# A change to a kernel

A Trainium2 kernel in raw Bass. Each change is traced through the code before it is run; then its result is given, and at the end why.

## The inputs

From the reference program:

~~~python
D_MODEL = 1024
BATCH = 1
SEQ = 1024
DEPTH = 1
ATTN_HEADS = 8
ATTN_KV_HEADS = 2
ATTN_HEAD_DIM = 64
WINDOW = 128
ATTN_BLOCK = 128
NUM_BUCKETS = 32
MAX_DISTANCE = 128
GLA_HEADS = 4
GLA_DK = 64
GLA_DV = 128
GLA_GATE_RANK = 16
GLA_GATE_NORM = 16.0
GLA_CHUNK = 64
D_FF = 4 * D_MODEL
EPS = 1e-6
N_MOD = 6
ATTN_Q = ATTN_HEADS * ATTN_HEAD_DIM
ATTN_KV = ATTN_KV_HEADS * ATTN_HEAD_DIM
GLA_K = GLA_HEADS * GLA_DK
GLA_V = GLA_HEADS * GLA_DV
SPLIT_SIZES = (ATTN_Q, ATTN_KV, ATTN_KV, GLA_K, GLA_K, GLA_V, GLA_V, GLA_GATE_RANK)
SPLIT_POINTS = tuple(int(s) for s in np.cumsum(SPLIT_SIZES)[:-1])
D_IN = int(sum(SPLIT_SIZES))
D_MIX = ATTN_Q + GLA_V
kernel_name = "hybrid_swa_gla_adaln_layer"
_drawn_inputs = setup_inputs
def setup_inputs(seed: int = 0) -> dict:
    key = jax.random.key(seed)
    ks = jax.random.split(key, 14)
    nrm = jax.random.normal
    f32 = jnp.float32
    return {
        "x": nrm(ks[0], (BATCH, SEQ, D_MODEL), f32),
        "c": nrm(ks[1], (BATCH, D_MODEL), f32),
        "w_ada": nrm(ks[2], (DEPTH, D_MODEL, N_MOD * D_MODEL), f32) * (0.5 * D_MODEL ** -0.5),
        "b_ada": nrm(ks[3], (DEPTH, N_MOD * D_MODEL), f32) * 0.01,
        "w_in": nrm(ks[4], (DEPTH, D_MODEL, D_IN), f32) * D_MODEL ** -0.5,
        "w_gate_up": nrm(ks[5], (DEPTH, GLA_GATE_RANK, GLA_K), f32) * GLA_GATE_RANK ** -0.5,
        "b_gate": nrm(ks[6], (DEPTH, GLA_K), f32) * 0.1,
        "gla_norm_g": 1.0 + 0.01 * nrm(ks[7], (DEPTH, GLA_DV), f32),
        "attn_sinks": nrm(ks[8], (DEPTH, ATTN_HEADS), f32) * 0.5,
        "rel_bias": nrm(ks[9], (NUM_BUCKETS, ATTN_HEADS), f32) * 0.5,
        "w_out": nrm(ks[10], (DEPTH, D_MIX, D_MODEL), f32) * D_MIX ** -0.5,
        "w_mlp_in": nrm(ks[11], (DEPTH, D_MODEL, D_FF), f32) * D_MODEL ** -0.5,
        "w_mlp_out": nrm(ks[12], (DEPTH, D_FF, D_MODEL), f32) * D_FF ** -0.5,
        "final_norm_g": 1.0 + 0.01 * nrm(ks[13], (D_MODEL,), f32),
    }
def setup_inputs(seed=0):
    import zlib
    import numpy as np
    out = dict(_drawn_inputs(seed))
    spreads = {}
    factors = {'b_ada': 3.586,
     'b_gate': 7.848,
     'gla_norm_g': 8.0,
     'attn_sinks': 8.0,
     'rel_bias': 3.143,
     'final_norm_g': 5.525}
    for name, (base, spread) in spreads.items():
        noise = np.random.default_rng([zlib.crc32(name.encode()), seed]).standard_normal(out[name].shape)
        drawn = base * np.exp(spread * noise) if base else spread * noise
        out[name] = __import__('jax').numpy.asarray(drawn.astype(out[name].dtype))
    for name, factor in factors.items():
        out[name] = (out[name] * factor).astype(out[name].dtype)
    return out
~~~

## The kernel

This version passes the check below. Parts that the changes do not touch are left out, as marked.

~~~python
import numpy as np
import concourse.bass as bass
from concourse import mybir
from concourse.alu_op_type import AluOpType as ALU
F32 = mybir.dt.float32
F32R = mybir.dt.float32r
I32 = mybir.dt.int32
ACT = mybir.ActivationFunctionType
AX = mybir.AxisListType
ds = bass.ds
P = 128
D = 1024
T = 1024
KT = D // P
NT = T // P
HALF = 512
# ... lines 17 to 27 left out
FF = 4096
# ... lines 29 to 47 left out
NU = FF // 512
NP = 7
# ... lines 50 to 54 left out
UP_P1, UP_P2, UP_P5, UP_P6, UP_P7, UP_P4, UP_P3 = range(NP)
HID_11, HID_12, HID_S1, HID_S2, HID_S3, HID_22, HID_S4 = range(NP)
NQ = 4
NS = NP * NQ
# ... lines 59 to 62 left out
DN_P1, DN_P2, DN_P6, DN_P5, DN_P7, DN_P4, DN_P3 = range(NP)
# ... lines 64 to 95 left out
def build(nc, x, c, w_ada, b_ada, w_in, w_gate_up, b_gate, gla_norm_g, attn_sinks, rel_bias,
          w_out, w_mlp_in, w_mlp_out, final_norm_g, identity, reversal, bucket_onehot, chunk_causal, out):
# ... lines 98 to 103 left out
    w_down_d = w_mlp_out[0].rearrange("(j q k p) n -> j q p k n", j=2, q=NQ, p=P)
    x1_rows = nc.dram_tensor("x1_rows", [T, D], F32, kind="Internal").ap().rearrange("(t p) d -> p t d", p=P)
    hid = nc.dram_tensor("hidden_forms", [NP, 2 * NU, P, HALF], F32, kind="Internal").ap()
# ... lines 107 to 113 left out
    ada_w_first = at(0, "ada_w_first", [2 * KT, D])
    x_in = at(64, "x_in", [NT, D])
    x_nrm = at(96, "x_nrm", [NT, D])
# ... lines 117 to 124 left out
    x1_nrm = (at(64, "x1_nrm0", [NT // 2, D]), at(0, "x1_nrm1", [NT // 2, D]))
    sq_junk = at(112, "sq_junk", [NT // 2, D])
# ... lines 127 to 144 left out
    dn_c = at(32, "dn_11_t2", [NQ, 4, HALF])
    dn_a = at(130, "dn_12_t1", [NQ, 4, HALF])
    dn_b = at(178, "dn_22_t3", [NQ, 4, HALF])
    dn_ring = (at(64, "dn_ring0", [4, HALF]), at(72, "dn_ring1", [4, HALF]))
    out_11, out_u2 = at(16, "out_11", [4, HALF]), at(24, "out_u2", [4, HALF])
    out_u3, out_21 = at(178, "out_u3", [4, HALF]), at(186, "out_21", [4, HALF])
    fin_junk = at(32, "fin_junk", [NT, D])
    gain = at(210, "gain", [D])
    x1 = at(130, "x1", [NT, D])
    ada_w = at(130, "ada_w", [4, D])
# ... lines 155 to 160 left out
    ada_acc = at(146, "ada_acc", [2, D])
    cum = at(146, "cum", [2, T])
    bias = at(146, "bias", [HEADS, 2 * P])
    ada_b = at(154, "ada_b", [D])
# ... lines 165 to 178 left out
    gate1 = at(210, "gate1", [D])
    gate2 = at(214, "gate2", [D])
# ... lines 181 to 207 left out
    s_x = [sem(f"x_landed{i}") for i in range(NT)]
    s_ada_first = [sem(f"ada_first_landed{i}") for i in range(KT)]
    s_zeros = sem("mask_and_state_zeros")
    s_sink = sem("sinks_landed")
    s_ident = sem("identity_landed")
    s_b_rows, s_b_full, s_b_col = sem("b_rows_landed"), sem("b_col_full"), sem("b_col_ready")
    s_ada_w = [sem(f"ada_w_landed{i}") for i in range(4)]
    s_ada_b = sem("ada_b_landed")
    s_z_raw = sem("z_raw_landed")
    s_raw = [sem("raw_landed0"), sem("raw_landed1")]
    s_c_exp, s_ada_used, s_ada_sum, s_ada_full, s_gate_full, s_gate_copied, s_ada_col = (
        sem(n) for n in ("c_exp", "ada_used", "ada_summed", "ada_full", "gate_full", "gate_copied", "ada_col"))
    s_gated, s_hi, s_lo = (sem(n) for n in ("raw_gated", "slot_hi", "slot_lo"))
    s_full, s_free = sem("psum_full"), sem("psum_free")
    s_sq, s_var, s_root, s_rms = (sem(n) for n in ("squares", "variance", "root", "rms"))
    s_nrm = [sem("normed0"), sem("normed1")]
    s_set = sem("memsets")
    s_bias_full, s_bias_read = sem("bias_turned"), sem("bias_read")
    s_rows_full, s_rows, s_rows_out, s_bias = (
        sem(n) for n in ("bias_rows_full", "bias_rows_copied", "bias_rows_written", "bias_landed"))
    s_act = sem("act_stage")
    s_zhi, s_zlo = sem("z_hi_done"), sem("z_lo_done")
    s_gate_v, s_gate_s = sem("gates_by_vector"), sem("gates_by_scalar")
    s_g_copy, s_sg_sum, s_sigmoid = sem("g_out_copied"), sem("silu_summed"), sem("sigmoid_ready")
    s_sg_e, s_sg, s_sg_full = sem("silu_exp"), sem("silu_ready"), sem("g_out_full")
    s_sc_full, s_sc_free, s_nm, s_exp, s_pn = (
        sem(n) for n in ("scores_full", "scores_read", "neg_max", "exps", "probs_ready"))
    s_pt_full, s_pt_2, s_pt_3 = sem("probs_t_full"), sem("probs_t_bank2_read"), sem("probs_t_bank3_read")
    s_oa_full, s_oa_hi, s_oa_lo = sem("attn_out_full"), sem("attn_out_hi"), sem("attn_out_lo")
    s_at_full, s_at = sem("gla_a_full"), sem("gla_a_masked")
    s_ks_full, s_ks = sem("gla_ks_full"), sem("gla_ks_copied")
    s_ds_full, s_st_b, s_st_a = sem("gla_ds_full"), sem("state_b_ready"), sem("state_a_ready")
    s_go_full, s_gsq, s_gvar, s_grt, s_og = (
        sem(n) for n in ("gla_o_full", "gla_squares", "gla_variance", "gla_root", "gla_out_ready"))
    s_gt_full, s_gt_hi, s_gt_lo = sem("gla_out_t_full"), sem("gla_out_t_hi"), sem("gla_out_t_lo")
    s_x1 = [sem("x1_landed0"), sem("x1_landed1")]
    s_vg_rows, s_o_rows = sem("vg_first_rows_read"), sem("out_slot_read")
    s_x1_out = [sem(f"x1_kept{i}") for i in range(2)]
    s_turn, s_aff_s, s_aff_v = sem("h_turned"), sem("h_by_scalar"), sem("h_by_vector")
    s_hhi, s_hlo, s_hsum = sem("h_form_hi"), sem("h_form_lo"), sem("h_form_sum")
    s_whi, s_wlo, s_wsum = sem("up_form_hi"), sem("up_form_lo"), sem("up_form_sum")
    s_prod = sem("up_product")
    s_p1, s_u2, s_u3, s_c21 = sem("up_p1_read"), sem("up_u2_read"), sem("up_u3_read"), sem("up_c21_read")
    s_c11, s_c22, s_c12 = sem("up_c11"), sem("up_c22"), sem("up_c12")
    s_hid = {n: sem(f"hidden_{n}") for n in (HID_11, HID_S3, HID_22, HID_12)}
    s_hid_sum = sem("hidden_sums")
# ... lines 254 to 260 stand in the diff
    s_d11, s_d22, s_dx1 = sem("down_c11"), sem("down_c22"), sem("down_x1")
    s_gfin = sem("final_gain_landed")
# ... lines 263 to 268 stand in the diff
    rows_sb = gate2[0:HEADS, 512:512 + 384]
    gain_col = vec(1)
# ... lines 271 to 276 stand in the diff
                raw_u[:, 1, 0:4, :], raw_u[:, 1, 4:8, :], raw_u[:, 0, 4:8, :])[f % NP]
    def down_form(n):
        p, q = n // NQ, n % NQ
        if p in (DN_P1, DN_P6):
            return dn_c[:, q, :, :]
        if p == DN_P5:
            return dn_a[:, q, :, :]
        if p == DN_P7:
            return dn_b[:, q, :, :]
        return dn_ring[q % 2][:, :, :]
    block = nc.Block()
    with block:
        @block.sync
        def _(sp):
            sp.dma_start(c_in, c[0].rearrange("(p k) -> p k", k=KT)).then_inc(s_c, 16)
            def ada_first(part):
                for j in range(KT // 2):
                    sp.dma_start(ada_w_first[:, part * KT + 2 * j:part * KT + 2 * j + 2, :],
                                 w_ada_d[:, 2 * j:2 * j + 2, part * D:(part + 1) * D])\
                        .then_inc(s_ada_first[part * KT // 2 + j], 16)
            def fill(s, par, sources):
                if not isinstance(s, int) or s >= 2:
                    sp.wait_ge(s_lo, s - 1)
                for dst, src in sources(par):
                    sp.dma_start(dst, src).then_inc(s_raw[par], 16)
            def raw_k(par):
                return raw[:, par, :].rearrange("p (k c) -> p k c", k=KT)
            def q_columns(s):
                return lambda par: [(raw_k(par)[:, :, m * P + g * DH:m * P + g * DH + DH],
                                     w_in_d[:, :, Q0 + g * 256 + (2 * s + m) * DH:Q0 + g * 256 + (2 * s + m) * DH + DH])
                                    for m in range(2) for g in range(2)]
            def columns(w, c0, width=256):
                return lambda par: [(raw_k(par)[:, 2 * j:2 * j + 2, :], w[:, 2 * j:2 * j + 2, ds(c0, width)])
                                    for j in range(4)]
            def wide_rows(c0, part):
                return lambda par: [(raw[:, par, j * HALF:(j + 1) * HALF], w_in_d[:, 4 * part + j, c0:c0 + HALF])
                                    for j in range(4)]
            ada_first(0)
            sp.dma_start(b_rows, b_ada[0].rearrange("(k p) -> k p", p=P)).then_inc(s_b_rows, 16)
            sp.dma_start(ident[:, :], identity).then_inc(s_ident, 16)
            sp.dma_start(onehot_sb, bucket_onehot).then_inc(s_small, 16)
            sp.dma_start(rel_ext[0:BUCKETS, :], rel_bias).then_inc(s_small, 16)
            fill(0, 0, columns(w_in_d, QG0))
            ada_first(1)
            for t in range(NT):
                sp.dma_start(x_in[:, t, :], x_d[:, t, :]).then_inc(s_x[t], 16)
# ... lines 323 to 325 left out
            sp.dma_start(sinks, attn_sinks[0:1, :].broadcast_to([P, HEADS])).then_inc(s_sink, 16)
# ... lines 327 to 352 left out
            def residual(*tiles):
                for t in tiles:
                    sp.dma_start(x1[:, t, :], x_d[:, t, :]).then_inc(s_x1[t // 4], 16)
            sp.wait_ge(s_sc_free, 4 * NT)
            residual(4, 5)
            sp.wait_ge(s_pt_full, 4 * NT)
            residual(1, 2)
            sp.wait_ge(s_oa_full, NT)
            fill(SLOT_O + 1, (SLOT_O + 1) % 2, out_rows(0, 1))
            sp.wait_ge(s_og, NT)
            residual(0, 3)
            sp.wait_ge(s_gt_lo, NT)
            residual(6, 7)
            fill(SLOT_O + 2, SLOT_O % 2, out_rows(HALF, 0))
            fill(SLOT_O + 3, (SLOT_O + 3) % 2, out_rows(HALF, 1))
            def up_load(u):
                for i in range(2):
                    for j in range(2):
                        cols = i * (FF // 2) + u * 256
                        sp.dma_start(up_raw[u % 2][:, i, 4 * j:4 * j + 4, :],
                                     w_up_d[:, 4 * j:4 * j + 4, cols:cols + 256]).then_inc(s_raw[u % 2], 16)
            def hid_store(form, u):
                sp.dma_start(hid[form, 2 * u:2 * u + 2].rearrange("m p c -> p m c"), hid_sb[form][:, :, :])\
                    .then_inc(s_hid_out[form], 16)
            sp.wait_ge(s_lo, SLOT_O + 4)
            up_load(0)
            for t in range(NT):
                sp.wait_ge(s_free, G_O + 8 + t + 1)
                sp.dma_start(x1_rows[:, t, :], x1[:, t, :]).then_inc(s_x1_out[t // 4], 16)
            sp.wait_ge(s_hlo, 2 * NP)
            up_load(1)
            def hid_sums_store(u):
                for i, form in enumerate((HID_S1, HID_S3, HID_S2, HID_S4)):
                    sp.wait_ge(s_hid_sum, 4 * u + i + 1)
                    hid_store(form, u)
            def hid_store_ready(form, u):
                sp.wait_ge(s_hid[form], u + 1)
                hid_store(form, u)
            def dn_h_load(n):
                p, q = n // NQ, n % NQ
                sp.wait_ge(s_hid_out[DOWN_HID[p]], 16 * (2 * q + 2))
                if n >= 2:
                    sp.wait_ge(s_dlo, 2 * (n - 2) + 1)
                for j in range(2):
# ... lines 397 to 413 stand in the diff
                hid_store_ready(HID_11, u)
                if u + 2 < NU:
                    sp.wait_ge(s_wlo, NP * (u + 1))
                    up_load(u + 2)
# ... lines 418 to 459 stand in the diff
            sp.wait_ge(s_out, 16 * NT)
        @block.gpsimd
        def _(pool):
            pool.memset(ones[:, :], 1.0).then_inc(s_set, 1)
            pool.wait_ge(s_set, 1)
            pool.memset(rel_ext[BUCKETS:BUCKETS + 1, :], LOWEST).then_inc(s_set, 1)
            for part in range(2, 6):
                if part in gate_rows:
                    if part == 5:
                        pool.wait_ge(s_ada_sum, 1)
                    pool.dma_start(ada_b[0:1, :], b_ada[0:1, part * D:(part + 1) * D]).then_inc(s_ada_b, 16)
                if part == 2:
                    pool.wait_ge(s_x[NT - 1], 16)
                for k in range(KT):
                    j = (part - 2) * KT + k
                    if j >= 4:
                        pool.wait_ge(s_ada_used, 2 * KT + j - 3)
                    pool.dma_start(ada_w[:, j % 4, :], w_ada_d[:, k, part * D:(part + 1) * D])\
                        .then_inc(s_ada_w[j % 4], 16)
                if part == 2:
                    pool.wait_ge(s_rows, 1)
                    pool.dma_start(bias_rows.ap(), rows_sb).then_inc(s_rows_out, 16)
            pool.wait_ge(s_ada_used, 6 * KT)
            pool.dma_start(w_gate[0:RANK, :], w_gate_up[0]).then_inc(s_wg, 16)
            with nc.allow_non_contiguous_dma(reason="128 gains, one a partition"):
                pool.dma_start(gain_col, gla_norm_g[0].rearrange("(p a) -> p a", a=1)).then_inc(s_gn, 16)
            pool.wait_ge(s_gate_v, 10)
            pool.memset(a_mask[:, :, :], 0.0).then_inc(s_zeros, 1)
            pool.memset(state_a[:, :, :], 0.0).then_inc(s_zeros, 1)
            pool.memset(prob[:, :, 0:P], LOWEST).then_inc(s_zeros, 1)
            for n in range(NT):
                pool.wait_ge(s_g_copy, n + 1)
                pool.tensor_scalar(g_low[:, :], g_copy[:, :], -1.0, 0.0, ALU.mult, ALU.max).then_inc(s_pool, 1)
                pool.wait_ge(s_pool, n + 1)
                pool.wait_ge(s_sg_e, n + 1)
# ... lines 495 to 500 stand in the diff
                return act_lo if part else act_hi
            def wsl(part, par):
                return (w_lo if part else w_hi)[:, par, :]
            def stationary_half(par, half, g, turned=None):
                for m in range(2):
                    if not isinstance(g, int) or g + m >= 4:
                        pe.wait_ge(s_free, g + m - 3)
                    n = 0
                    for k in range(KT):
                        if turned is not None and m == 0:
                            pe.wait_ge(s_free, turned + k)
                        for a, b in ((0, 0), (0, 1), (1, 0)):
                            w = wsl(a, par)[:, k * 256 + m * P:k * 256 + m * P + P]
                            mm = pe.matmul(bank[2 * half + m][:, :], w,
                                           act(b)[:, k, half * HALF:half * HALF + HALF],
                                           start=(n == 0), stop=(n == 3 * KT - 1))
                            n += 1
                    mm.then_inc(s_full, 1)
            def stationary_weights(s, par, g):
                pe.wait_ge(s_lo, s + 1)
                for half in range(2):
                    stationary_half(par, half, g + 2 * half)
            def moving_weights(s, par, g, tiles, stat, kt, width, split_last=False):
                pe.wait_ge(s_lo, s + 1)
                for i, t in enumerate(tiles):
                    if split_last and t == 2:
                        pe.wait_ge(s_oa_lo, NT)
                    if split_last and t == NT - 1:
                        pe.wait_ge(s_gt_lo, NT)
                    if not isinstance(g, int) or g + i >= 4:
                        pe.wait_ge(s_free, g + i - 3)
                    n = 0
                    for k in range(kt):
                        for a, b in ((0, 0), (0, 1), (1, 0)):
                            mm = pe.matmul(bank[i % 4][:, 0:width], stat(a, k, t),
                                           wsl(b, par)[:, k * width:(k + 1) * width],
                                           start=(n == 0), stop=(n == 3 * kt - 1))
                            n += 1
                    mm.then_inc(s_full, 1)
            def tok_act(a, k, t):
                return act(a)[:, k, t * P:(t + 1) * P]
            def ada(part):
# ... lines 543 to 606 left out
            pe.wait_ge(s_wg, 16)
# ... lines 608 to 621 left out
            def wide_pass(s, t, b, part, last):
# ... lines 623 to 628 left out
                if last is not None:
                    mm.then_inc(last, 1)
            for quad in range(2):
                for part in range(2):
                    pe.wait_ge(s_lo, SLOT_T + part + 1)
                    for t in range(4 * quad, 4 * quad + 4):
                        if part == 0:
                            pe.wait_ge(s_free, G_T + t - 3)
                        last = s_full if part == 1 else (s_vg_rows if t == NT - 1 else None)
                        wide_pass(SLOT_T + part, t, bank[t % 4][:, :], part, last)
# ... lines 639 to 778 left out
            def turn(half, tiles):
                pe.wait_ge(s_nrm[half], 2)
                for k in tiles:
# ... lines 782 to 802 left out
            def up_product(u, i, m):
                f = NP * u + i
# ... lines 805 to 827 left out
                elif i == UP_P4:
# ... lines 829 to 840 left out
                mm.then_inc(s_prod, 1)
            for u in range(NU):
                for i in range(NP):
# ... lines 844 to 847 left out
            def down_matmuls(n, k, t, first, last):
                b = bank[DOWN_BANKS[n // NQ][t]][:, :]
                i = 0
                for x, y in ((0, 0), (0, 1), (1, 0)):
                    mm = pe.matmul(b, (hid_hi, hid_lo)[x][n % 2][:, k, t * P:(t + 1) * P],
                                   (dn_hi, dn_lo)[y][n % 2][:, k, :], start=(first and i == 0), stop=(last and i == 2),
                                   skip_group_check=True)
                    i += 1
                if last:
                    mm.then_inc(s_dfull, 1)
                return mm
            def bank_ready(p, t):
                if p == DN_P1:
                    if t < 2:
                        pe.wait_ge(s_c11, 2 * NU - 1 + t)
                elif p == DN_P2:
                    if t < 2:
                        pe.wait_ge(s_c12, 2 * NU - 1 + t)
                    else:
                        pe.wait_ge(s_c21, 2 * NU)
                elif p == DN_P6:
                    pe.wait_ge(s_dp1, t + 1)
                elif p == DN_P5:
                    pe.wait_ge(s_d11, t + 1)
                elif p == DN_P7:
                    pe.wait_ge(s_du2, t + 1)
                elif p == DN_P4:
# ... lines 875 to 877 left out
            for n in range(NS - 1):
                p, q = n // NQ, n % NQ
                pe.wait_ge(s_dlo, 2 * n + 2)
                for k in range(4):
                    for t in range(4):
                        if q == 0 and k == 0:
                            bank_ready(p, t)
                        mm = down_matmuls(n, k, t, DOWN_STARTS[p] and q == 0 and k == 0, q == NQ - 1 and k == 3)
                if q < NQ - 1:
                    mm.then_inc(s_step, 1)
            pe.wait_ge(s_dlo, 2 * NS)
            for t in range(4):
                for k in range(4):
                    down_matmuls(NS - 1, k, t, False, k == 3)
        @block.vector
        def _(v):
            own = Chain(v, s_vch)
            def gate_slot(s, par, row, kt, width):
                o = raw[:, par, :].rearrange("p (k c) -> p k c", k=kt)
                v.tensor_tensor(o, o, row.unsqueeze(1).broadcast_to([P, kt, width]), ALU.mult).then_inc(s_gated, 1)
            def gate_out_slot(s, par, row):
                o = raw[:, par, :].rearrange("p (k c) -> p k c", k=4)
                rows = row.unsqueeze(1).broadcast_to([P, 4, HALF])
# ... lines 901 to 907 left out
            def landed(par, count):
# ... lines 909 to 916 left out
            def ada_part(part):
# ... lines 918 to 923 left out
                for k in range(KT):
                    if part < 2:
                        v.wait_ge(s_ada_first[(part * KT + k) // 2], 16)
                        w = ada_w_first[:, part * KT + k, :]
                    else:
                        j = (part - 2) * KT + k
                        v.wait_ge(s_ada_w[j % 4], 16 * (j // 4 + 1))
# ... lines 931 to 937 left out
                if part in gate_rows:
                    v.wait_ge(s_ada_used, (part + 1) * KT)
                    v.wait_ge(s_ada_b, 16 if part == 2 else 32)
# ... lines 941 to 946 left out
            def norm_var(half, norms):
                cols = slice(4 * half, 4 * half + 4)
                v.wait_ge(s_sq, norms + half + 1)
                v.tensor_scalar(var[:, cols], ssq[:, cols], 1.0 / D, EPS, ALU.mult, ALU.add).then_inc(s_var, 1)
# ... lines 951 to 954 left out
            def norm_scale(src, dst, half, norms):
                norm_newton(half, norms)
                v.wait_ge(s_rms, norms + half + 1)
                for t in range(4 * half, 4 * half + 4):
                    ins = v.tensor_scalar(dst[:, t, :], src[:, t, :], rstd[:, t:t + 1], None, ALU.mult)
# ... lines 960 to 985 left out
            def features(s, half, g):
                for m in range(2):
                    full(g + m)
                    if s == 3:
                        dst = (k_t[:, P + half * HALF:P + (half + 1) * HALF] if m == 0 else
                               gks_t[:, 0, half * HALF:(half + 1) * HALF])
                    else:
                        buf, tile = dests[s][m]
                        dst = buf[:, tile, half * HALF:(half + 1) * HALF]
                    v.tensor_copy(dst, bank[2 * half + m][:, :]).then_inc(s_free, 1)
# ... lines 996 to 1042 left out
            def gates():
# ... lines 1044 to 1060 left out
                for tt in range(2):
# ... lines 1062 to 1066 left out
                    v.tensor_tensor(c3, cum_last3[:, tt, :].unsqueeze(2).broadcast_to([P, NCH, CHUNK]), c3,
# ... lines 1068 to 1113 left out
            def gla_mask(n):
                for hh in range(2):
                    ins = v.copy_predicated(a_mask[:, hh:GLA_HEADS:2, :],
                                            tri[:, :].bitcast(I32).unsqueeze(1).broadcast_to([P, 2, P]),
# ... lines 1118 to 1154 left out
            landed(SLOT_O % 2, LAND * (SLOT_O // 2 + 1))
# ... lines 1156 to 1181 left out
            def gated_out_slot(i):
                so = SLOT_O + i
                landed(so % 2, LAND * (so // 2 + 1))
# ... lines 1185 to 1206 left out
            def second_scale(half):
                norm_newton(half, 2)
                v.wait_ge(s_rms, 2 + half + 1)
                for t in range(4):
                    ins = v.tensor_scalar(x1_nrm[half][:, t, :], x1[:, 4 * half + t, :],
# ... lines 1212 to 1224 left out
            def form_sum(name, dst, x, y):
                v.tensor_tensor(h_full[dst][:, :, :], h_full[x][:, :, :], h_full[y][:, :, :], ALU.subtract)\
                    .then_inc(s_hsum, 1)
            for t in range(NT):
                full(G_O + t)
                if t % 4 == 0:
                    v.wait_ge(s_x1[t // 4], 64)
                d = x1[:, t, 0:HALF]
# ... lines 1233 to 1240 left out
            for t in range(NT):
                full(G_O + 8 + t)
                d = x1[:, t, HALF:D]
# ... lines 1244 to 1272 left out
            def up_add(u, dst, bank_of, ready, i, done):
                for m in range(2):
                    v.wait_ge(ready, 2 * u + m + 1)
                    v.wait_ge(s_prod, 14 * u + 2 * i + m + 1)
                    o = hid_sb[dst][:, m, :]
                    v.tensor_tensor(o, o, bank[bank_of[m]][:, :], ALU.add).then_inc(done, 1)
            def hidden_sums(u):
# ... lines 1280 to 1283 left out
                v.wait_ge(s_hid_out[HID_S1], 16 * u)
                v.tensor_tensor(s1, h21, h22, ALU.add).then_inc(s_hid_sum, 1)
                v.tensor_tensor(h21, h11, h21, ALU.subtract).then_inc(s_hid_sum, 1)
                v.wait_ge(s_hid_out[HID_S2], 16 * u)
                v.wait_ge(s_hid_sum, 4 * u + 1)
                v.tensor_tensor(s2, s1, h11, ALU.subtract).then_inc(s_hid_sum, 1)
                v.wait_ge(s_hid_out[HID_S4], 16 * u)
                v.wait_ge(s_hid_sum, 4 * u + 3)
                v.tensor_tensor(s4, h12, s2, ALU.subtract).then_inc(s_hid_sum, 1)
            def next_lo(f):
                if f < NP * NU:
                    wide_lo(f)
            def next_sum(u, i):
                if u < NU:
                    up_sum(u, i)
            def down_lo(n):
                v.wait_ge(s_dhi, 2 * n + 1)
                v.tensor_tensor(hid_lo[n % 2][:, :, :], hid_raw[n % 2][:, :, :], hid_hi[n % 2][:, :, :], ALU.subtract)\
                    .then_inc(s_dlo, 1)
                v.wait_ge(s_dhi, 2 * n + 2)
                v.tensor_tensor(dn_lo[n % 2][:, :, :], down_form(n), dn_hi[n % 2][:, :, :], ALU.subtract)\
                    .then_inc(s_dlo, 1)
            for u in range(NU):
                f = NP * u
                if u > 0:
                    up_add(u - 1, HID_S3, Z_UP, s_u2, UP_P3, s_c12)
                    wide_lo(f + 3)
                    hidden_sums(u - 1)
                    wide_lo(f + 4)
                    up_add(u, HID_11, Y_UP, s_p1, UP_P2, s_c11)
                    wide_lo(f + 5)
                else:
                    up_add(u, HID_11, Y_UP, s_p1, UP_P2, s_c11)
                    wide_lo(4)
                    form_lo("T3")
                    wide_lo(5)
                    form_lo("22")
                    form_sum("T4", "T4", "21", "T2")
                wide_lo(f + 6)
                if u == 0:
                    form_lo("T4")
                next_sum(u + 1, 0)
                next_sum(u + 1, 1)
                next_lo(f + 7)
                next_sum(u + 1, 2)
                if u == NU - 1:
                    down_lo(0)
                up_add(u, HID_22, Z_UP, s_u3, UP_P5, s_c22)
                next_lo(f + 8)
                next_sum(u + 1, 3)
                next_lo(f + 9)
            up_add(NU - 1, HID_S3, Z_UP, s_u2, UP_P3, s_c12)
            down_lo(1)
# ... lines 1337 to 1344 stand in the diff
                v.tensor_tensor(z, z, y, ALU.add).then_inc(s_dsum, 1)
            def down_t4(q):
                v.wait_ge(s_dn_ring[q % 2], 32 * ((NQ + q) // 2 + 1))
                o = dn_ring[q % 2][:, :, :]
                v.tensor_tensor(o, o, dn_c[:, q, :, :], ALU.subtract).then_inc(s_dt4, 1)
            def wide_gate(l):
                return gate2[:, l * HALF:(l + 1) * HALF].unsqueeze(1).broadcast_to([P, 4, HALF])
            def gated_add(o, half, l):
                own.link(v.tensor_tensor(o, o, wide_gate(l), ALU.mult))
                d = x1[:, 4 * half:4 * half + 4, l * HALF:(l + 1) * HALF]
                v.tensor_tensor(d, d, o, ALU.add).then_inc(s_dx1, 1)
            def final_var(i):
                v.wait_ge(s_sq, 4 + i + 1)
                v.tensor_scalar(var[:, i:i + 1], ssq[:, i:i + 1], 1.0 / D, EPS, ALU.mult, ALU.add).then_inc(s_var, 1)
            def final_scale(i, t):
                v.wait_ge(s_root, 4 + i + 1)
                newton(rstd[:, i:i + 1], var[:, i:i + 1], newt[:, i:i + 1]).then_inc(s_rms, 1)
                v.wait_ge(s_rms, 4 + i + 1)
                v.scalar_tensor_tensor(x1[:, t, :], x1[:, t, :], rstd[:, i:i + 1], gain[:, :], ALU.mult, ALU.mult)\
                    .then_inc(s_fin, 1)
            def last_add(i, p, banks, t, l):
                v.wait_ge(s_dfull, 4 * p + t % 4 + 1)
                o = out_21[:, t % 4, :]
                own.link(v.tensor_tensor(o, bank[banks[t % 4]][:, :], gate2[:, l * HALF:(l + 1) * HALF], ALU.mult))
                d = x1[:, t, l * HALF:(l + 1) * HALF]
                v.tensor_tensor(d, d, o, ALU.add).then_inc(s_dx1, 1)
            v.wait_ge(s_gate_copied, 2)
            for n in range(1, NS):
                if n + 1 < NS:
                    down_lo(n + 1)
                if NQ * DN_P4 - 2 <= n < NQ * DN_P4 + 2:
                    down_t4(n - (NQ * DN_P4 - 2))
                if 4 <= n < 4 + NQ:
                    down_sums(n - 4)
                if n == 8:
                    for t in range(4):
                        v.wait_ge(s_dfull, 4 * DN_P2 + t + 1)
# ... lines 1382 to 1388 stand in the diff
                    gated_add(out_u2[:, :, :], 0, 1)
                if n == 20:
                    for t in range(4):
                        v.wait_ge(s_du3, t + 1)
# ... lines 1393 to 1405 stand in the diff
                    for i in range(4):
                        final_scale(i, 4 + i)
            for t in range(4):
                last_add(4 + t, DN_P3, Y_DOWN, t, 1)
                if t > 0:
                    final_var(3 + t)
                    final_scale(3 + t, t - 1)
            final_var(7)
            final_scale(7, 3)
        @block.scalar
        def _(a):
            a.preload_act_table_set("natural_log_exp_and_others")
            own = Chain(a, s_sch)
            def split_hi(s, par, used, gated=None):
                if gated is not None:
                    a.wait_ge(s_gated, gated)
                else:
                    count = (LAND * (s // 2 + 1) if isinstance(s, int)
                             else s * (LAND // 2) + (LAND if par == 0 else LAND // 2))
                    a.wait_ge(s_raw[par], count)
                if used is not None:
                    a.wait_ge(s_full, used)
                a.activation(w_hi[:, par, :], raw[:, par, :], ACT.Copy).then_inc(s_hi, 1)
            def root(y, vv, t):
                own.link(a.activation(t, vv, ACT.Ln))
                return a.activation(y, t, ACT.Exp, scale=-0.5)
            def square(src, dst, t, ready):
                a.wait_ge(*ready(t))
                ins = a.activation(dst[:, t, :], src[:, t, :], ACT.Square, accum_out=ssq[:, t:t + 1])
                if t % 4 == 3:
                    ins.then_inc(s_sq, 1)
            def norm_root(half, norms):
                a.wait_ge(s_var, norms + half + 1)
                root(rstd[:, 4 * half:4 * half + 4], var[:, 4 * half:4 * half + 4], lnv[:, 4 * half:4 * half + 4])\
                    .then_inc(s_root, 1)
            def norm_hi(half, k, g, shift, scale):
                b = bank[(g + k) % 4][:, :]
                a.wait_ge(s_full, g + k + 1)
                hi = act_hi[:, k, half * HALF:(half + 1) * HALF]
                affine = dict(bias=ada_col[:, shift * KT + k:shift * KT + k + 1],
                              scale=ada_col[:, scale * KT + k:scale * KT + k + 1])
                if k % 2 == 0:
# ... lines 1448 to 1454 left out
            def landed_x(t):
                return s_x[t], 16
# ... lines 1457 to 1519 left out
            def mix_hi(tiles, n, b, wait, done):
                a.wait_ge(wait, n + 1)
                a.activation(act_hi[:, tiles, ds(n * P, P)], b[:, :].rearrange("p (t q) -> p t q", t=4), ACT.Copy)\
# ... lines 1523 to 1579 left out
            def wide_hi(f):
                u, i = f // NP, f % NP
# ... lines 1582 to 1585 left out
                if f >= 4:
                    a.wait_ge(s_prod, 2 * (f - 3))
# ... lines 1588 to 1590 left out
            def next_hi(f):
                if f < NP * NU:
# ... lines 1593 to 1595 left out
            def second_square(t):
                a.wait_ge(*whole(t))
                o = x1_nrm[0][:, t, :] if t < 4 else sq_junk[:, t - 4, :]
                ins = a.activation(o, x1[:, t, :], ACT.Square, accum_out=ssq[:, t:t + 1])
# ... lines 1600 to 1606 left out
            def form_hi(name):
                for j in range(2):
# ... lines 1609 to 1617 left out
                    if name == "T4":
                        a.wait_ge(s_hlo, 2 * NP - 2)
# ... lines 1620 to 1637 left out
            def kept(dst, u, m, i, done):
                a.wait_ge(s_prod, 14 * u + 2 * i + m + 1)
                a.wait_ge(s_hid_sum, 4 * u)
                a.wait_ge(s_hid_out[dst], 16 * u)
                a.activation(hid_sb[dst][:, m, :], bank[X_UP[m]][:, :], ACT.Copy).then_inc(done, 1)
            def relu_squared(dst, u, ready):
                a.wait_ge(ready, 2 * u + 2)
                o = hid_sb[dst][:, :, :]
                own.link(a.activation(o, o, ACT.Relu))
                a.activation(o, o, ACT.Square).then_inc(s_hid[dst], 1)
            def relu_squared_21(u):
                a.wait_ge(s_hid_sum, 4 * u)
                a.wait_ge(s_hid_out[HID_12], 16 * u)
                for m in range(2):
                    a.wait_ge(s_prod, 14 * u + 2 * UP_P4 + m + 1)
# ... lines 1653 to 1656 left out
            def down_hi(n):
                p, q = n // NQ, n % NQ
                a.wait_ge(s_dn_h[n % 2], 32 * (n // 2 + 1))
                if n >= 2 and (n - 2) % NQ == NQ - 1:
                    a.wait_ge(s_dfull, 4 * ((n - 2) // NQ + 1))
                elif n >= 2:
                    a.wait_ge(s_step, n - 1 - (n - 1) // NQ)
                elif n == 0:
                    a.wait_ge(s_prod, 14 * (NU - 1) + 2 * UP_P2 + 2)
                else:
                    a.wait_ge(s_wlo, NP * NU)
                a.activation(hid_hi[n % 2][:, :, :], hid_raw[n % 2][:, :, :], ACT.Copy).then_inc(s_dhi, 1)
                if n == 1:
                    a.wait_ge(s_prod, 14 * (NU - 1) + 2 * UP_P6 + 2)
                if p == DN_P1:
                    a.wait_ge(s_dn_c[q], FIRST + 32)
                elif p == DN_P2 or p == DN_P3:
                    r = q if p == DN_P2 else 2 * NQ + q
                    a.wait_ge(s_dn_ring[q % 2], 32 * (r // 2 + 1))
                elif p == DN_P4:
                    a.wait_ge(s_dt4, q + 1)
                else:
                    a.wait_ge(s_dsum, 3 * q + {DN_P6: 3, DN_P5: 2, DN_P7: 1}[p])
                a.activation(dn_hi[n % 2][:, :, :], down_form(n), ACT.Copy).then_inc(s_dhi, 1)
            for u in range(NU):
                f = NP * u
# ... lines 1683 to 1691 left out
                    for k in range(0, KT, 2):
                        affine(1, k)
                    form_hi("T1")
                    form_hi("T2")
                    wide_hi(4)
                    form_hi("T3")
                wide_hi(f + 5)
                relu_squared(HID_11, u, s_c11)
                if u == 0:
                    form_hi("22")
                wide_hi(f + 6)
                kept(HID_S3, u, 0, UP_P6, s_u2)
                kept(HID_S3, u, 1, UP_P6, s_u2)
                if u == 0:
                    form_hi("T4")
                next_hi(f + 7)
                if u == NU - 1:
                    down_hi(0)
                kept(HID_22, u, 0, UP_P7, s_u3)
                kept(HID_22, u, 1, UP_P7, s_u3)
                next_hi(f + 8)
                relu_squared(HID_22, u, s_c22)
                relu_squared_21(u)
                next_hi(f + 9)
            down_hi(1)
            relu_squared(HID_S3, NU - 1, s_c12)
            def down_kept(o, p, done):
                for t in range(4):
                    a.wait_ge(s_dfull, 4 * p + t + 1)
                    a.activation(o[:, t, :], bank[X_DOWN[t]][:, :], ACT.Copy).then_inc(done, 1)
            def final_square(i, t):
                a.wait_ge(s_dx1, 3 + i + 1)
                a.activation(fin_junk[:, i, :], x1[:, t, :], ACT.Square, accum_out=ssq[:, i:i + 1]).then_inc(s_sq, 1)
            def final_root(i):
                a.wait_ge(s_var, 4 + i + 1)
                root(rstd[:, i:i + 1], var[:, i:i + 1], lnv[:, i:i + 1]).then_inc(s_root, 1)
            for n in range(1, NS):
                if n == 4:
                    a.wait_ge(s_prod, 14 * NU)
                    down_kept(out_11, DN_P1, s_dp1)
                if n == 12:
                    down_kept(out_u2, DN_P6, s_du2)
                if n == 20:
# ... lines 1735 to 1741 stand in the diff
                        final_root(i)
            for t in range(4):
                final_square(4 + t, t)
                final_root(4 + t)
_INS = ["x", "c", "w_ada", "b_ada", "w_in", "w_gate_up", "b_gate", "gla_norm_g", "attn_sinks", "rel_bias",
        "w_out", "w_mlp_in", "w_mlp_out", "final_norm_g"]
def kernel(**inputs):
    import concourse.bacc as bacc
    from concourse.bass_utils import run_bass_kernel_spmd
    nc = bacc.Bacc("TRN2", target_bir_lowering=False, num_devices=1, dynamic_dma_scratch_size=DGE_SCRATCH)
    arrays, args = {}, []
    given = {n: np.ascontiguousarray(inputs[n]) for n in _INS}
    given.update(constants())
    for name, a in given.items():
        arrays[f"in_{name}"] = a
        args.append(nc.dram_tensor(f"in_{name}", a.shape, F32, kind="ExternalInput").ap())
    args.append(nc.dram_tensor("out", (1, T, D), F32, kind="ExternalOutput").ap())
    build(nc, *args)
    r = run_bass_kernel_spmd(nc, [arrays], core_ids=[0])
    return r.results[0]["out"]
~~~

## The check

Each version is built for the chip and then run in the instruction-level simulator with its race detector on. The run must end, and the outputs must be finite and agree with the reference within bounds. A version can fail by a data race, a semaphore race, a deadlock, NaN or inf, wrong values, a read of memory that it has not written, or a refusal by the build. The simulator fills memory that was never written with NaN and refuses most reads of bytes that still belong to an earlier tile.

## Change 1, to the kernel above

~~~diff
--- before.py
+++ after.py
@@ -254,7 +254,7 @@
     s_hid_out = [sem(f"hidden_form_out{i}") for i in range(NP)]
     s_dn_h = [sem("down_hidden_landed0"), sem("down_hidden_landed1")]
     s_dn_ring = [sem("down_ring_landed0"), sem("down_ring_landed1")]
-    s_dn_a, s_dn_b, s_dn_c = s_x[0:NQ], s_x[NQ:2 * NQ], s_ada_first[0:NQ]
+    s_dn_ab, s_dn_c = s_ada_w, s_ada_first[0:NQ]
     s_dhi, s_dlo, s_dsum, s_dt4 = sem("down_hi"), sem("down_lo"), sem("down_sums"), sem("down_t4")
     s_step, s_dfull = sem("down_step"), sem("down_bank_full")
     s_dp1, s_du2, s_du3 = sem("down_p1_read"), sem("down_u2_read"), sem("down_u3_read")
@@ -263,6 +263,7 @@
     s_fin, s_out = sem("final_rows"), sem("out_written")
     s_vch, s_sch, s_pool = sem("vector_own"), sem("scalar_own"), sem("gpsimd_own")
     s_gn, s_wg = sem("gla_gain_landed"), sem("w_gate_landed")
+    s_x1_back = (s_ada_b, s_wg)
     gate_rows = {2: gate1, 5: gate2}
     b_rows = gate1[0:6 * KT, 0:P]
     onehot_sb = gate2[0:BUCKETS + 1, 0:384]
@@ -271,6 +272,8 @@
     LAND = 64
     RAW_DONE = (7 * LAND, 6 * LAND)
     FIRST = 16
+    AB_FIRST = 16 * 4 * KT // 4
+    BACK_FIRST = (32, 16)
     def up_form(f):
         raw_u = up_raw[f // NP % 2]
         return (raw_u[:, 0, 0:4, :], raw_u[:, 0, 4:8, :], up_s1[f // NP % 2][:, :, :], raw_u[:, 0, 0:4, :],
@@ -397,17 +400,10 @@
                     sp.dma_start(hid_raw[n % 2][:, 2 * j:2 * j + 2, :],
                                  hid[DOWN_HID[p], 4 * q + 2 * j:4 * q + 2 * j + 2].rearrange("m p c -> p m c"))\
                         .then_inc(s_dn_h[n % 2], 16)
-            def dn_load(dst, block_of, q, landed):
-                j, l = block_of
+            def dn_c_load(q):
                 for k in range(2):
-                    sp.dma_start(dst[:, 2 * k:2 * k + 2, :],
-                                 w_down_d[j, q][:, 2 * k:2 * k + 2, l * HALF:(l + 1) * HALF]).then_inc(landed, 16)
-            def dn_ring_load(r):
-                q = r % NQ
-                if r >= 2:
-                    step = (NQ * DN_P2, NQ * DN_P4, NQ * DN_P3)[(r - 2) // NQ] + (r - 2) % NQ
-                    sp.wait_ge(s_dlo, 2 * step + 2)
-                dn_load(dn_ring[r % 2], ((1, 0), (1, 0), (1, 1))[r // NQ], q, s_dn_ring[r % 2])
+                    sp.dma_start(dn_c[:, q, 2 * k:2 * k + 2, :],
+                                 w_down_d[0, q][:, 2 * k:2 * k + 2, 0:HALF]).then_inc(s_dn_c[q], 16)
             for u in range(NU):
                 if u > 0:
                     hid_sums_store(u - 1)
@@ -418,42 +414,18 @@
                 if u == NU - 1:
                     dn_h_load(0)
                     sp.wait_ge(s_prod, 14 * u + 2 * UP_P5 + 2)
-                    for q in range(2):
-                        dn_load(dn_c[:, q], (0, 0), q, s_dn_c[q])
+                    dn_c_load(0)
+                    dn_c_load(1)
                     dn_h_load(1)
                 hid_store_ready(HID_22, u)
                 if u == NU - 1:
                     sp.wait_ge(s_prod, 14 * u + 2 * UP_P7 + 2)
-                    for q in range(2, NQ):
-                        dn_load(dn_c[:, q], (0, 0), q, s_dn_c[q])
+                    dn_c_load(2)
+                    dn_c_load(3)
                 hid_store_ready(HID_12, u)
             hid_sums_store(NU - 1)
-            sp.wait_ge(s_prod, 14 * NU)
-            dn_h_load(2)
-            dn_ring_load(0)
-            dn_ring_load(1)
-            for form in range(NP):
-                sp.wait_ge(s_hid_out[form], 16 * NU)
-            def dn_ab_load(q):
-                dn_load(dn_a[:, q], (0, 1), q, s_dn_a[q])
-                dn_load(dn_b[:, q], (1, 1), q, s_dn_b[q])
-            dn_ab_load(0)
-            dn_h_load(3)
-            dn_ab_load(1)
-            for n in range(4, NS):
+            for n in range(2, NS):
                 dn_h_load(n)
-                if n in (4, 6):
-                    dn_ab_load(n // 2)
-                if 6 <= n < 8:
-                    dn_ring_load(n - 4)
-                if n == NQ * DN_P5 + 3:
-                    sp.wait_ge(s_dlo, 2 * (NQ * DN_P5 + 4))
-                    for t in range(NT):
-                        sp.dma_start(x1[:, t, :], x1_rows[:, t, :]).then_inc(s_x1[t // 4], 16)
-                    sp.dma_start(gain[:, :], final_norm_g.rearrange("(a d) -> a d", a=1).broadcast_to([P, D]))\
-                        .then_inc(s_gfin, 16)
-                if NQ * DN_P4 - 2 <= n < NS - 2:
-                    dn_ring_load(4 + n - (NQ * DN_P4 - 2))
             for t in (4, 5, 6, 7, 0, 1, 2, 3):
                 sp.wait_ge(s_fin, (t - 4) % NT + 1)
                 sp.dma_start(out_d[:, t, :], x1[:, t, :]).then_inc(s_out, 16)
@@ -495,6 +467,41 @@
                 pool.tensor_tensor(silu_g[:, :], silu_g[:, :], g_low[:, :], ALU.add).then_inc(s_sg_sum, 1)
                 pool.wait_ge(s_sigmoid, n + 1)
                 pool.tensor_tensor(silu_g[:, :], g_copy[:, :], silu_g[:, :], ALU.mult).then_inc(s_sg, 1)
+            def dn_load(dst, block_of, q, landed):
+                j, l = block_of
+                for k in range(2):
+                    pool.dma_start(dst[:, 2 * k:2 * k + 2, :],
+                                   w_down_d[j, q][:, 2 * k:2 * k + 2, l * HALF:(l + 1) * HALF]).then_inc(landed, 16)
+            def dn_ring_load(r):
+                q = r % NQ
+                if r >= 2:
+                    step = (NQ * DN_P2, NQ * DN_P4, NQ * DN_P3)[(r - 2) // NQ] + (r - 2) % NQ
+                    pool.wait_ge(s_dlo, 2 * step + 2)
+                dn_load(dn_ring[r % 2], ((1, 0), (1, 0), (1, 1))[r // NQ], q, s_dn_ring[r % 2])
+            def dn_ab_load(q):
+                dn_load(dn_a[:, q], (0, 1), q, s_dn_ab[q])
+                dn_load(dn_b[:, q], (1, 1), q, s_dn_ab[q])
+            def residual_again(*tiles):
+                for t in tiles:
+                    pool.dma_start(x1[:, t, :], x1_rows[:, t, :]).then_inc(s_x1_back[t // 4], 16)
+            pool.wait_ge(s_prod, 14 * NU)
+            dn_ring_load(0)
+            dn_ring_load(1)
+            for form in range(NP):
+                pool.wait_ge(s_hid_out[form], 16 * NU)
+            for q in range(NQ):
+                pool.wait_ge(s_dlo, 2 * q + 4)
+                dn_ab_load(q)
+            for r in range(2, 6):
+                dn_ring_load(r)
+            pool.wait_ge(s_dlo, 2 * (NQ * DN_P5 + 4))
+            residual_again(0, 1, 2, 3)
+            pool.wait_ge(s_dlo, 2 * (NQ * DN_P7 + 2))
+            residual_again(4, 5, 6, 7)
+            pool.dma_start(gain[:, :], final_norm_g.rearrange("(a d) -> a d", a=1).broadcast_to([P, D]))\
+                .then_inc(s_gfin, 16)
+            for r in range(6, 3 * NQ):
+                dn_ring_load(r)
         @block.tensor
         def _(pe):
             def act(part):
@@ -1337,8 +1344,7 @@
             hidden_sums(NU - 1)
             def down_sums(q):
                 x, y, z = dn_a[:, q, :, :], dn_b[:, q, :, :], dn_c[:, q, :, :]
-                v.wait_ge(s_dn_a[q], FIRST + 32)
-                v.wait_ge(s_dn_b[q], FIRST + 32)
+                v.wait_ge(s_dn_ab[q], AB_FIRST + 64)
                 v.tensor_tensor(y, y, x, ALU.subtract).then_inc(s_dsum, 1)
                 v.tensor_tensor(x, x, z, ALU.subtract).then_inc(s_dsum, 1)
                 v.wait_ge(s_dsum, 3 * q + 1)
@@ -1382,7 +1388,7 @@
                         v.tensor_tensor(out_11[:, t, :], out_11[:, t, :], bank[Y_DOWN[t]][:, :], ALU.add)\
                             .then_inc(s_d11, 1)
                 if n == 17:
-                    v.wait_ge(s_x1[0], 128)
+                    v.wait_ge(s_x1_back[0], BACK_FIRST[0] + 64)
                     gated_add(out_11[:, :, :], 0, 0)
                 if n == 18:
                     v.wait_ge(s_du2, 4)
@@ -1393,13 +1399,13 @@
                         v.tensor_tensor(out_u3[:, t, :], out_u3[:, t, :], bank[Y_DOWN[t]][:, :], ALU.add)\
                             .then_inc(s_d22, 1)
                 if n == 21:
-                    v.wait_ge(s_x1[1], 128)
+                    v.wait_ge(s_x1_back[1], BACK_FIRST[1] + 64)
                     v.wait_ge(s_d22, 4)
                     gated_add(out_u3[:, :, :], 1, 1)
                 if n == 24:
                     for t in range(4, NT):
                         last_add(t - 4, DN_P4, X_DOWN, t, 0)
-                if n == 25:
+                if n == 26:
                     v.wait_ge(s_gfin, 16)
                     for i in range(4):
                         final_var(i)
@@ -1735,7 +1741,7 @@
                     down_kept(out_u3, DN_P7, s_du3)
                 if n + 1 < NS:
                     down_hi(n + 1)
-                if n == 25:
+                if n == 26:
                     for i in range(4):
                         final_square(i, 4 + i)
                     for i in range(4):
~~~

### Trace

1. The hunks, in order.
 - Semaphores: `s_dn_a`, `s_dn_b` (were `s_x`) become `s_dn_ab = s_ada_w`; `s_dn_c` stays.
 - New names: `s_x1_back = (s_ada_b, s_wg)`, `AB_FIRST`, `BACK_FIRST = (32, 16)`.
 - SP: `dn_load` becomes `dn_c_load`; the ring, a/b, x1 and gain loads leave SP with `wait_ge(s_prod, 14 * NU)`, the `s_hid_out` loop and two `s_dlo` waits; `dn_h_load` runs plainly for n = 2..27.
 - GpSimd: those loads are appended after the silu loop.
 - Vector: `down_sums` waits `s_dn_ab[q]`; steps 17 and 21 wait `s_x1_back`; the final norm of tiles 4-7 moves from n = 25 to 26. Scalar moves its part likewise.

2. Reused counts. `ada_w` loads run j = 0..31 over four semaphores: 8 each, 8*16 = 128. `AB_FIRST = 16*4*8//4 = 128`, so they agree. `dn_ab_load(q)` issues four DMAs, 64 more, and the vector waits for 192, the full total; no partial count is used. `s_ada_b` is raised for parts 2 and 5: 32. Four tiles add 64, and step 17 waits for 96. `s_wg` takes 16 from `w_gate`, then 64, and step 21 waits for 80. Lines 323-325 and 327-352, where SP could also raise `s_wg`, are left out; `pe.wait_ge(s_wg, 16)` and the single printed increment agree with 16.

3. Could an old wait be met by a new increment? The last `s_ada_w` waits precede `s_ada_used` reaching 48, and GpSimd has `wait_ge(s_ada_used, 6 * KT)` long before. The vector waits on `s_ada_b` precede its `s_ada_used` for part 5. PE's wait on `s_wg` precedes its products, and GpSimd waits `s_prod` 112. All earlier DMAs on these three semaphores came from the GpSimd queue too. Old and new counts are therefore ordered.

4. SP without the removed waits. `dn_h_load(2)` now may run before product 112. It writes `hid_raw[0]`, already in use since `dn_h_load(0)`, so only its readers count: `down_hi(0)` and the first half of `down_lo(0)`. `wait_ge(s_dlo, 2 * (n - 2) + 1)` gives 1, raised by the lo subtraction, which waited `s_dhi` 1. Middle n = 14 waits 25; last n = 27 waits 51. Each follows the lo of n - 2.

5. Are the hidden forms in DRAM complete at those reads? n = 2 waits `s_hid_out[...]` 96, six stores. A seventh store of a form needs its slot rewritten, and `kept` has `wait_ge(s_hid_out[dst], 16 * u)`, so 96 cannot be filled early there. `relu_squared_21` and `hidden_sums` carry the same kind of wait. `DOWN_HID` is not shown; these loads kept the per-form wait unchanged. For q = 3 the wait is 128, the whole total.

6. Ring regions. `dn_ring` is at 64-80 KiB. GpSimd waits `s_prod` 112 before loads 0 and 1, the same condition that SP held. That covers the up forms' hi and lo reads, since PE waited for them. Do `dn_a` (130-162) and `dn_b` (178-210) overwrite hidden forms in flight? The loop `pool.wait_ge(s_hid_out[form], 16 * NU)` moved along with them. The final S4 store also follows `s_hid_sum` 32, the last vector read of the forms in `hidden_sums(7)`.

7. GpSimd order by hand. The a/b loads wait `s_dlo` 4, 6, 8, 10. Vector iteration n calls `down_lo(n + 1)`, so after iterations 1, 2, 3 the value is 6, 8, 10, without needing any `down_sums`. Iteration 4 runs `down_lo(5)`, which uses ring load 1, then `down_sums(0)`: its loads are released. Iteration 5 needs n = 6, ring load 2, which waits `2*4+2` = 10, reached in iteration 3. Load 3 waits 12 (iteration 4); n = 7 is wanted in iteration 6. Loads 4 and 5 wait 14 and 16.

8. Does `down_lo(8)` in iteration 7 come before its sums? P6 with q = 0 needs `s_dsum` 3, finished in iteration 4. For q = 3, n = 11 in iteration 10 needs 12, given in iteration 7. No cycle.

9. Return of x1. `wait_ge(s_dlo, 2 * (NQ * DN_P5 + 4))` is 32: lo of n = 15, the last P5 read of `dn_a`, on the vector in iteration 14. Tiles 0-3 cover 130-146 and 4-7 cover 146-162, both inside `dn_a`. Iteration 17 uses the first half. The second waits 36, reached in iteration 16, and is needed in iteration 21. `x1_rows` was written by SP DMAs. No wait on `s_x1_out` is printed; that line is left out. Any wait the engines held before reusing x1's bytes reaches GpSimd through `s_dhi` and `s_dlo` as well as it reached SP.

10. Late ring loads follow the x1 loads. `down_t4(0)` and `(1)` at n = 18, 19 use loads 4, 5. Load 6 waits 42: n = 20, done in iteration 19, and `down_t4(2)` is in iteration 20. Load 7 waits 44 from iteration 20, used in 21 after `down_lo(22)`, which needs only `s_dt4` 3. Load 8 waits 46 (iteration 21) for n = 24 in 23. Load 11 waits 52 (iteration 24) for n = 27 in 26. GpSimd's queue holds nothing behind a condition that a later load must meet.

11. Ring counts: the even slot takes loads 0, 2, 4, 6, 8, 10; `down_t4(0)` waits 32*3 = 96, loads 0, 2, 4. Load 6 is issued only after n = 20 was consumed, so no partial completion crosses.

12. Final norm at n = 26. Scalar runs `down_hi(27)` and then four squares waiting `s_dx1` 4..7. The gated adds give 3 and the n = 24 `last_add` calls give 4..7. The vector runs `down_lo(27)`, waits `s_gfin`, then the variances; scalar issues all squares before roots, so no crossing. `fin_junk` at 32-64 overlies `dn_c`, last read in `down_t4(3)`; scalar waited `s_dt4` 4 before it. `gain` at 210 overlies `gate1`, whose uses end with the output projection.

13. Legality. Plain fp32 copies from GpSimd are SWDGE, which the Trainium skill's DMA page allows, and none touches PSUM. That page also says that descriptors live in an SBUF carveout; `DGE_SCRATCH` is left out. Each `dn_load` DMA has 256 runs of 2 KiB, 16 per engine, against 128 for `ada_w`. Nothing printed shows an overflow.

14. Weighing. No printed fault stands. The riskiest access is the return of x1 over `dn_a`, closed by `pool.wait_ge(s_dlo, 2 * (NQ * DN_P5 + 4))`. The forecast is a pass, with the unseen scratch size and the unseen `s_wg` and `s_x1_out` lines as the remaining doubt.

Verdict before the run: it passes the check (chance of passing: 82 in 100).

### Result

The version passed the check. It also gave the right result on a Trainium2 chip.

## Why change 1 passed

A near version failed with a data race:

~~~text
RaceCondition: Single-core race (core 0)
WRITE(dn_ring0_117) without proper synchronization with prior op READ(h_hi_22_75) which is PE instruction #3277, but this WRITE is only synchronized with PE instructions through #3262. The current op is SDMA packets on SWDGE queue 0 (qPoolDynamic) engines 0,1,2,3,4,5,6,7,8,9,10,11,12,13,14,15 (#37 on engine 0).
Prior Instruction I-4538 :  PE Matmult out=[dt.float32@bank1_set:[[512, 128], [1, 512]]] in=[dt.float32r@h_hi_22_75_set:[[2048, 128], [1, 512]], dt.float32r@up_lo3_96_set+128:[[1024, 128], [1, 128]]] start_tensor_calc=False stop_tensor_calc=False tile_size=(128, 128) tile_position=(0, 0) 
[cut]
~~~

From that version to this one:

~~~diff
--- before.py
+++ after.py
@@ -485,9 +485,7 @@
                 for t in tiles:
                     pool.dma_start(x1[:, t, :], x1_rows[:, t, :]).then_inc(s_x1_back[t // 4], 16)
-            last = 14 * (NU - 1)
-            pool.wait_ge(s_prod, last + 2 * UP_P4 + 2)
+            pool.wait_ge(s_prod, 14 * NU)
             dn_ring_load(0)
             dn_ring_load(1)
-            pool.wait_ge(s_prod, 14 * NU)
             for form in range(NP):
                 pool.wait_ge(s_hid_out[form], 16 * NU)
~~~

The change moves the ring loads to GpSimd, and their first write is where it could most easily break. `dn_ring_load(0)` and `dn_ring_load(1)` skip the `s_dlo` wait because of `if r >= 2`, so only the preceding `pool.wait_ge(s_prod, 14 * NU)` holds them back.

`NU` is 8, so that wait asks for 112. `UP_P4` is 5 and `UP_P3` is 6 in the printed order. `mm.then_inc(s_prod, 1)` raises the count twice per product, so the two halves of the last `UP_P3` raise it to 111 and 112.

The near version placed both loads after `last + 2 * UP_P4 + 2`, which is 98 + 12 = 110, and waited for 112 only afterwards. Its message names the pair: a WRITE of `dn_ring0_117` against READ `h_hi_22_75` by PE #3277, with the write ordered only through PE #3262. That read is likely part of `UP_P3`, the only product after 110; the message does not print the product.

The rule comes from the message: a write over bytes that another engine reads needs a synchronisation that reaches the prior reader. The Trainium skill's architecture page also says that engines synchronise only through semaphores. Waiting for 112 before the loads covers the last matmul of the up products.

The trace in hindsight. The forecast was right. Step 6 decided it, with "GpSimd waits `s_prod` 112 before loads 0 and 1". It spoke of the up forms and did not name `h_hi_22`, the buffer in the message; step 14 ranked the x1 return as riskier.

Step 4 is false in "now may run before product 112": `hid_sums_store(NU - 1)` first waits for `s_hid_sum` 29, and `hidden_sums(NU - 1)` follows the `up_add` that waits for `s_prod` 112.

Step 3 is false in "precede its `s_ada_used` for part 5": `v.wait_ge(s_ada_used, (part + 1) * KT)`, 48, stands before the `s_ada_b` wait.

Steps 2, 3, 5, 9, 12 and 13 rested partly on left-out lines. The pass settles the scratch, `s_wg` and `s_x1_out` doubts for the check.

To carry over. When loads into reused SBUF move to another queue, compare the value of the first wait before them with the last increment made by any reader of the overlaid bytes.
